# Placement of the rounding of projection weight units 6 to 8 in the ScalarE stream of the input projection

A Trainium2 kernel in raw Bass, reviewed for correctness before it was run.

## The reference

~~~python
import math
import jax
import jax.numpy as jnp
from jax import lax
import numpy as np
D_MODEL = 1024
BATCH = 1
SEQ = 1024
DEPTH = 2
DEC_BATCH = 8
DEC_SEQ = 1
PAST_LEN = 1024
PAGE_SIZE = 128
HEAD_DIM = 64
N_HEADS_EVEN = D_MODEL // HEAD_DIM
HEADS_A = N_HEADS_EVEN // 2
HEADS_B = N_HEADS_EVEN - HEADS_A
D_A = HEADS_A * HEAD_DIM
D_B = HEADS_B * HEAD_DIM
D_MIX_EVEN = D_A + D_B
P_EVEN = 3 * D_A + HEADS_A + 3 * D_B
SCALE = HEAD_DIM ** -0.5
ROPE_DIM = HEAD_DIM // 4
ROPE_THETA = 500000.0
Q_BLOCK = 128
DILATIONS = (1, 4, 16)
DIL_BAND = 128
WIN_MAX = DIL_BAND * max(DILATIONS)
CHUNK = 128
D_C = D_MODEL
C_GROUPS = 8
C_GROUP_DIM = D_C // C_GROUPS
D_FF = -(-8 * D_MODEL // (3 * 256)) * 256
N_EVEN = (DEPTH + 1) // 2
N_ODD = DEPTH // 2
NORM_EPS = 1e-6
kernel_name = 'fox_dilated_gmlp_hybrid_step'
def rms_norm(x, g):
    xf = x.astype(jnp.float32)
    y = xf * lax.rsqrt(jnp.mean(xf * xf, axis=-1, keepdims=True) + NORM_EPS)
    return (y * g.astype(jnp.float32)).astype(x.dtype)
def layer_norm(x, g, b):
    xf = x.astype(jnp.float32)
    xc = xf - jnp.mean(xf, axis=-1, keepdims=True)
    y = xc * lax.rsqrt(jnp.mean(xc * xc, axis=-1, keepdims=True) + NORM_EPS)
    return (y * g.astype(jnp.float32) + b.astype(jnp.float32)).astype(x.dtype)
def partial_rope(x, pos):
    half = ROPE_DIM // 2
    inv_freq = ROPE_THETA ** (-jnp.arange(0, ROPE_DIM, 2, dtype=jnp.float32) / ROPE_DIM)
    ang = pos.astype(jnp.float32)[:, None] * inv_freq[None, :]
    cos = jnp.cos(ang)[:, None, :]
    sin = jnp.sin(ang)[:, None, :]
    xr = x[..., :ROPE_DIM].astype(jnp.float32)
    x1, x2 = xr[..., :half], xr[..., half:]
    rot = jnp.concatenate([x1 * cos - x2 * sin, x2 * cos + x1 * sin], axis=-1).astype(x.dtype)
    return jnp.concatenate([rot, x[..., ROPE_DIM:]], axis=-1)
def even_project(h, pos, w_in, b_f, g_qa, g_ka, g_qb, g_kb):
    n, t, _ = h.shape
    z = h @ w_in
    ob = 3 * D_A + HEADS_A
    heads = lambda u, nh: u.reshape(n, t, nh, HEAD_DIM)
    qa = rms_norm(heads(z[..., 0:D_A], HEADS_A), g_qa)
    ka = rms_norm(heads(z[..., D_A:2 * D_A], HEADS_A), g_ka)
    va = heads(z[..., 2 * D_A:3 * D_A], HEADS_A)
    logf = jax.nn.log_sigmoid(z[..., 3 * D_A:ob].astype(jnp.float32) + b_f.astype(jnp.float32))
    qb = partial_rope(rms_norm(heads(z[..., ob:ob + D_B], HEADS_B), g_qb), pos)
    kb = partial_rope(rms_norm(heads(z[..., ob + D_B:ob + 2 * D_B], HEADS_B), g_kb), pos)
    vb = heads(z[..., ob + 2 * D_B:ob + 3 * D_B], HEADS_B)
    return qa, ka, va, logf, qb, kb, vb
def fox_block(q, c_q, pos_q, k, v, c_k, pos_k):
    s = jnp.einsum('nqhe,nkhe->nhqk', q, k, preferred_element_type=jnp.float32) * SCALE
    s = s + (jnp.swapaxes(c_q, 1, 2)[..., :, None] - jnp.swapaxes(c_k, 1, 2)[..., None, :])
    s = jnp.where(pos_k[None, :] <= pos_q[:, None], s, -jnp.inf)
    p = jax.nn.softmax(s, axis=-1)
    return jnp.einsum('nhqk,nkhe->nqhe', p, v.astype(jnp.float32))
def fox_attention(q, k, v, c_q, c_k, pos_q, pos_k):
    n, t, h, e = q.shape
    if t <= Q_BLOCK or t % Q_BLOCK != 0:
        return fox_block(q, c_q, pos_q, k, v, c_k, pos_k)
    nb = t // Q_BLOCK
    qb = q.reshape(n, nb, Q_BLOCK, h, e).swapaxes(0, 1)
    cb = c_q.reshape(n, nb, Q_BLOCK, h).swapaxes(0, 1)
    pb = pos_q.reshape(nb, Q_BLOCK)
    out = lax.map(lambda blk: fox_block(blk[0], blk[1], blk[2], k, v, c_k, pos_k), (qb, cb, pb))
    return out.swapaxes(0, 1).reshape(n, t, h, e)
def dilated_band_prompt(q, k, v, dil):
    n, s_len, h, e = q.shape
    band = DIL_BAND
    L = s_len // dil
    nb = -(-L // band)
    Lp = nb * band
    def sub(t):
        t = t.reshape(n, L, dil, h, e).transpose(0, 2, 1, 3, 4)
        return jnp.pad(t, ((0, 0), (0, 0), (0, Lp - L), (0, 0), (0, 0)))
    def band_keys(t):
        tp = jnp.pad(t, ((0, 0), (0, 0), (band, 0), (0, 0), (0, 0)))
        prev = tp[:, :, :Lp].reshape(n, dil, nb, band, h, e)
        cur = t.reshape(n, dil, nb, band, h, e)
        return jnp.concatenate([prev, cur], axis=3)
    qs = sub(q).reshape(n, dil, nb, band, h, e)
    kb = band_keys(sub(k))
    vb = band_keys(sub(v))
    s = jnp.einsum('ngbqhe,ngbkhe->ngbhqk', qs, kb, preferred_element_type=jnp.float32) * SCALE
    qi = jnp.arange(band)[:, None]
    ki = jnp.arange(2 * band)[None, :]
    dist = qi + band - ki
    key_ok = (jnp.arange(nb)[:, None] * band - band + jnp.arange(2 * band)[None, :]) >= 0
    valid = ((dist >= 0) & (dist <= band))[None, :, :] & key_ok[:, None, :]
    s = jnp.where(valid[:, None, :, :], s, -jnp.inf)
    m = jnp.max(s, axis=-1, keepdims=True)
    ex = jnp.exp(s - m)
    l = jnp.sum(ex, axis=-1, keepdims=True)
    out = jnp.einsum('ngbhqk,ngbkhe->ngbqhe', ex / l, vb.astype(jnp.float32))
    lse = (m + jnp.log(l))[..., 0]
    out = out.reshape(n, dil, Lp, h, e)[:, :, :L].transpose(0, 2, 1, 3, 4).reshape(n, s_len, h, e)
    lse = lse.transpose(0, 1, 2, 4, 3).reshape(n, dil, Lp, h)[:, :, :L].transpose(0, 2, 1, 3).reshape(n, s_len, h)
    return out, lse
def dilated_mixture_prompt(q, k, v):
    outs, lses = [], []
    for dil in DILATIONS:
        o, l = dilated_band_prompt(q, k, v, dil)
        outs.append(o)
        lses.append(l)
    w = jax.nn.softmax(jnp.stack(lses, axis=0), axis=0)
    return jnp.sum(w[..., None] * jnp.stack(outs, axis=0), axis=0)
def dilated_mixture_decode(q, kc, vc, pos_q, first_pos):
    j = jnp.arange(DIL_BAND + 1, dtype=jnp.int32)
    dil = jnp.array(DILATIONS, dtype=jnp.int32)
    idx = (pos_q - first_pos)[:, None, None] - dil[None, :, None] * j[None, None, :]
    valid = idx >= 0
    idxc = jnp.maximum(idx, 0)
    kg = jnp.take(kc, idxc, axis=1)
    vg = jnp.take(vc, idxc, axis=1)
    s = jnp.einsum('nthe,ntpjhe->ntphj', q, kg, preferred_element_type=jnp.float32) * SCALE
    s = jnp.where(valid[None, :, :, None, :], s, -jnp.inf)
    m = jnp.max(s, axis=-1, keepdims=True)
    ex = jnp.exp(s - m)
    l = jnp.sum(ex, axis=-1, keepdims=True)
    o = jnp.einsum('ntphj,ntpjhe->ntphe', ex / l, vg.astype(jnp.float32))
    lse = (m + jnp.log(l))[..., 0]
    w = jax.nn.softmax(lse, axis=2)
    return jnp.sum(w[..., None] * o, axis=2)
def merge_heads(oa, ob, w_out, dtype):
    n, t = oa.shape[:2]
    o = jnp.concatenate([oa.reshape(n, t, D_A), ob.reshape(n, t, D_B)], axis=-1).astype(dtype)
    return o @ w_out
def even_prompt(h, pos, proj, w_out):
    qa, ka, va, logf, qb, kb, vb = even_project(h, pos, *proj)
    c = jnp.cumsum(logf, axis=1)
    oa = fox_attention(qa, ka, va, c, c, pos, pos)
    ob = dilated_mixture_prompt(qb, kb, vb)
    return merge_heads(oa, ob, w_out, h.dtype), ka, va, logf, kb, vb
def even_sample(h, pos, proj, w_out, cache_a_k, cache_a_v, cache_a_logf, state_b_k, state_b_v, page_table, li):
    n, t, _ = h.shape
    qa, ka, va, logf, qb, kb, vb = even_project(h, pos, *proj)
    ka_past = cache_a_k[li, page_table].reshape(n, PAST_LEN, HEADS_A, HEAD_DIM)
    va_past = cache_a_v[li, page_table].reshape(n, PAST_LEN, HEADS_A, HEAD_DIM)
    lf_past = cache_a_logf[li, page_table].reshape(n, PAST_LEN, HEADS_A)
    kc = jnp.concatenate([ka_past, ka], axis=1)
    vc = jnp.concatenate([va_past, va], axis=1)
    c = jnp.cumsum(jnp.concatenate([lf_past.astype(jnp.float32), logf], axis=1), axis=1)
    pos_k = jnp.arange(PAST_LEN + t, dtype=jnp.int32)
    oa = fox_attention(qa, kc, vc, c[:, PAST_LEN:], c, pos, pos_k)
    buf_len = state_b_k.shape[2]
    kbc = jnp.concatenate([state_b_k[li], kb], axis=1)
    vbc = jnp.concatenate([state_b_v[li], vb], axis=1)
    ob = dilated_mixture_decode(qb, kbc, vbc, pos, PAST_LEN - buf_len)
    return merge_heads(oa, ob, w_out, h.dtype), ka, va, logf, kb, vb
def chunk_mix(v, w_s, b_s):
    n, t, _ = v.shape
    tp = -(-t // CHUNK) * CHUNK
    vp = jnp.pad(v, ((0, 0), (0, tp - t), (0, 0))).reshape(n, tp // CHUNK, CHUNK, C_GROUPS, C_GROUP_DIM)
    mask = jnp.tril(jnp.ones((CHUNK, CHUNK), dtype=bool))
    w = jnp.where(mask[None], w_s, 0.0)
    o = jnp.einsum('gts,ncsgd->nctgd', w, vp) + jnp.swapaxes(b_s, 0, 1)[None, None, :, :, None]
    return o.reshape(n, tp, D_C)[:, :t]
def chunk_gmlp(h, w_in, g_v, b_v, w_s, b_s, w_out):
    z = jax.nn.gelu(h @ w_in, approximate=False)
    u, v = z[..., :D_C], z[..., D_C:]
    v = layer_norm(v, g_v, b_v)
    return (u * chunk_mix(v, w_s, b_s).astype(u.dtype)) @ w_out, v
def swiglu(h, w_gate_up, w_down):
    gu = h @ w_gate_up
    return (jax.nn.silu(gu[..., :D_FF]) * gu[..., D_FF:]) @ w_down
def setup_inputs(seed: int = 0) -> dict:
    key = jax.random.key(seed)
    ks = jax.random.split(key, 32)
    n_pages = PAST_LEN // PAGE_SIZE
    n_used = DEC_BATCH * n_pages
    n_phys = (5 * n_used + 3) // 4
    buf_len = min(WIN_MAX, PAST_LEN)
    nrm = lambda k, shape, scale: jax.random.normal(k, shape, jnp.float32) * scale
    gain = lambda k, shape: 1.0 + 0.02 * jax.random.normal(k, shape, jnp.float32)
    page_table = jax.random.permutation(ks[7], n_phys)[:n_used].reshape(DEC_BATCH, n_pages).astype(jnp.int32)
    return {
        'x_prompt': nrm(ks[0], (BATCH, SEQ, D_MODEL), 1.0),
        'x_sample': nrm(ks[1], (DEC_BATCH, DEC_SEQ, D_MODEL), 1.0),
        'cache_a_k': nrm(ks[2], (N_EVEN, n_phys, PAGE_SIZE, HEADS_A, HEAD_DIM), 1.0),
        'cache_a_v': nrm(ks[3], (N_EVEN, n_phys, PAGE_SIZE, HEADS_A, HEAD_DIM), 1.0),
        'cache_a_logf': jax.nn.log_sigmoid(nrm(ks[4], (N_EVEN, n_phys, PAGE_SIZE, HEADS_A), 1.0)),
        'state_b_k': nrm(ks[5], (N_EVEN, DEC_BATCH, buf_len, HEADS_B, HEAD_DIM), 1.0),
        'state_b_v': nrm(ks[6], (N_EVEN, DEC_BATCH, buf_len, HEADS_B, HEAD_DIM), 1.0),
        'page_table': page_table,
        'norm_mix': gain(ks[8], (DEPTH, D_MODEL)),
        'norm_ffn': gain(ks[9], (DEPTH, D_MODEL)),
        'w_in_even': nrm(ks[10], (N_EVEN, D_MODEL, P_EVEN), D_MODEL ** -0.5),
        'b_forget': nrm(ks[11], (N_EVEN, HEADS_A), 0.1),
        'g_q_a': gain(ks[12], (N_EVEN, HEAD_DIM)),
        'g_k_a': gain(ks[13], (N_EVEN, HEAD_DIM)),
        'g_q_b': gain(ks[14], (N_EVEN, HEAD_DIM)),
        'g_k_b': gain(ks[15], (N_EVEN, HEAD_DIM)),
        'w_out_even': nrm(ks[16], (N_EVEN, D_MIX_EVEN, D_MODEL), D_MIX_EVEN ** -0.5),
        'w_in_c': nrm(ks[17], (N_ODD, D_MODEL, 2 * D_C), D_MODEL ** -0.5),
        'g_v_c': gain(ks[18], (N_ODD, D_C)),
        'b_v_c': nrm(ks[19], (N_ODD, D_C), 0.02),
        'w_spatial': nrm(ks[20], (N_ODD, C_GROUPS, CHUNK, CHUNK), CHUNK ** -0.5),
        'b_spatial': nrm(ks[21], (N_ODD, C_GROUPS, CHUNK), 0.02),
        'w_out_c': nrm(ks[22], (N_ODD, D_C, D_MODEL), D_C ** -0.5),
        'w_gate_up': nrm(ks[23], (DEPTH, D_MODEL, 2 * D_FF), D_MODEL ** -0.5),
        'w_down': nrm(ks[24], (DEPTH, D_FF, D_MODEL), D_FF ** -0.5),
    }
def reference(x_prompt, x_sample, cache_a_k, cache_a_v, cache_a_logf, state_b_k, state_b_v, page_table,
              norm_mix, norm_ffn, w_in_even, b_forget, g_q_a, g_k_a, g_q_b, g_k_b, w_out_even,
              w_in_c, g_v_c, b_v_c, w_spatial, b_spatial, w_out_c, w_gate_up, w_down):
    pos_p = jnp.arange(SEQ, dtype=jnp.int32)
    pos_s = PAST_LEN + jnp.arange(DEC_SEQ, dtype=jnp.int32)
    keep = min(WIN_MAX, SEQ)
    ak_p, av_p, alf_p, bk_p, bv_p = [], [], [], [], []
    ak_s, av_s, alf_s, bk_s, bv_s = [], [], [], [], []
    cv_s = []
    xp, xs = x_prompt, x_sample
    for layer in range(DEPTH):
        hp = rms_norm(xp, norm_mix[layer])
        hs = rms_norm(xs, norm_mix[layer])
        li = layer // 2
        if layer % 2 == 0:
            proj = (w_in_even[li], b_forget[li], g_q_a[li], g_k_a[li], g_q_b[li], g_k_b[li])
            yp, ka, va, lf, kb, vb = even_prompt(hp, pos_p, proj, w_out_even[li])
            ak_p.append(ka)
            av_p.append(va)
            alf_p.append(lf)
            bk_p.append(kb[:, SEQ - keep:])
            bv_p.append(vb[:, SEQ - keep:])
            ys, ka, va, lf, kb, vb = even_sample(hs, pos_s, proj, w_out_even[li], cache_a_k, cache_a_v,
                                                 cache_a_logf, state_b_k, state_b_v, page_table, li)
            ak_s.append(ka)
            av_s.append(va)
            alf_s.append(lf)
            bk_s.append(kb)
            bv_s.append(vb)
        else:
            cpar = (w_in_c[li], g_v_c[li], b_v_c[li], w_spatial[li], b_spatial[li], w_out_c[li])
            yp, _ = chunk_gmlp(hp, *cpar)
            ys, v_rows = chunk_gmlp(hs, *cpar)
            cv_s.append(v_rows)
        xp = xp + yp
        xs = xs + ys
        xp = xp + swiglu(rms_norm(xp, norm_ffn[layer]), w_gate_up[layer], w_down[layer])
        xs = xs + swiglu(rms_norm(xs, norm_ffn[layer]), w_gate_up[layer], w_down[layer])
    return (xp, xs, jnp.stack(ak_p), jnp.stack(av_p), jnp.stack(alf_p), jnp.stack(bk_p), jnp.stack(bv_p),
            jnp.stack(ak_s), jnp.stack(av_s), jnp.stack(alf_s), jnp.stack(bk_s), jnp.stack(bv_s), jnp.stack(cv_s))
_drawn_inputs = setup_inputs
def setup_inputs(seed=0):
    import zlib
    import numpy as np
    out = dict(_drawn_inputs(seed))
    spreads = {}
    factors = {'norm_ffn': 2.827,
     'g_q_a': 8.0,
     'g_k_a': 2.805,
     'g_q_b': 8.0,
     'g_k_b': 2.977,
     'g_v_c': 8.677,
     'b_v_c': 8.387,
     'b_spatial': 19.863}
    for name, (base, spread) in spreads.items():
        noise = np.random.default_rng([zlib.crc32(name.encode()), seed]).standard_normal(out[name].shape)
        drawn = base * np.exp(spread * noise) if base else spread * noise
        out[name] = jnp.asarray(drawn.astype(out[name].dtype))
    for name, factor in factors.items():
        out[name] = (out[name] * factor).astype(out[name].dtype)
    return out
~~~

## The kernel before

This version passed the check below.

Parts that the change does not touch are left out, as marked.

~~~python
from contextlib import ExitStack
import concourse.bass as bass
from concourse import mybir
ALU = mybir.AluOpType
ACT = mybir.ActivationFunctionType
AX = mybir.AxisListType.X
F32 = mybir.dt.float32
F32R = mybir.dt.float32r
BF16 = mybir.dt.bfloat16
I32 = mybir.dt.int32
P = 128
D = 1024
KT = D // P
SEQ = 1024
NS = 8
T = NS + SEQ
TT = 1 + SEQ // P
HEADS = 8
HD = 64
DH = HEADS * HD
FF = 2816
FT = FF // P
GF = 2
STEPS = FT // GF
PAGES = 8
N_PHYS = 80
EPS = 1e-6
SCALE = HD ** -0.5
NEG = -1e30
BLOCKS = [(0, NS + 3 * P), (NS + 3 * P, 3 * P), (NS + 6 * P, 2 * P)]
NB = len(BLOCKS)
RAW = 2
SPL = 6
IN_UNITS = 4
SLOTS = PAGES + 3
LW = 32
LOG = SLOTS + 1
BASE_FG, BASE_OUT = 4, 25
BASE_F0 = BASE_OUT + 8
BASE_V = BASE_F0 + 6 * STEPS
BASE_U = BASE_V + 8
BASE_OC = BASE_U + 8
BASE_F1 = BASE_OC + 8
UNITS = BASE_F1 + 6 * STEPS
# ... lines 45 to 51 left out
class Counted:
    def __init__(self, sem, start):
        self.sem, self.start = sem, start
    def wait(self, eng, value):
        if not isinstance(value, int) or value > 0:
            eng.wait_ge(self.sem, value + self.start)
def is_first(i):
    return isinstance(i, int) and i == 0
def peeled_loop(eng, count, body):
# ... lines 61 to 63 left out
def build(nc, a):
    with ExitStack() as ctx:
        used = [nc.sbuf_base]
        ctx.enter_context(nc.sbuf_tensor("arena", [P, (nc.sbuf_usable_end - nc.sbuf_base) // 4 - 16], F32))
# ... lines 68 to 75 left out
        def sem(name):
            return ctx.enter_context(nc.semaphore(name))
# ... lines 78 to 100 left out
        BW = BLOCKS[0][1]
# ... lines 102 to 104 left out
        NH = 4
        hs = [place(f"hs{j}", [P, BW]) for j in range(NH)]
        norm_end = used[0]
        NX = 4
        xs_memory = used[0]
        xs = [place(f"xs{j}", [P, D]) for j in range(NX)]
        NZ = 3
# ... lines 112 to 137 left out
        VM_LATE = place("VM_LATE", [P, 2, D])
# ... lines 139 to 144 left out
        VM_EARLY = place("VM_EARLY", [P, 6, D])
# ... lines 146 to 152 left out
        RT = place("RT", [P, KT, P])
# ... lines 154 to 158 left out
        NY = 4
# ... lines 160 to 165 left out
        KR = 6
        assert LOG == 2 * KR
        NO = 4
# ... lines 169 to 172 left out
        QT = place("QT", [P, SEQ])
# ... lines 174 to 188 left out
        PT = [[place(f"PT{h}{j}", [P, 8 - j, P]) for j in range(2)] for h in range(2)]
        O = [place(f"O{j}", [P, P]) for j in range(NO)]
        MV = place("MV", [P, DH])
# ... lines 192 to 196 left out
        L = place("L", [P, LOG, HEADS])
# ... lines 198 to 217 left out
        ps = ctx.enter_context(nc.psum_tensor("ps", [P, 8, 512], F32))
        q_prompt = nc.dram_tensor("q_prompt", (2, SEQ, DH), F32).ap()
        q_sample = nc.dram_tensor("q_sample", (2, NS, DH), F32).ap()
        c_dram = nc.dram_tensor("c_dram", (HEADS, SEQ), F32).ap()
# ... lines 222 to 234 left out
        GU = 2 * NB * GF
        HB = NB * GF
        DN = NB * KT
        ffn_sem = {k: (sem(f"ffn_{k}"), n * STEPS) for k, n in (
            ("gu_ps", GU), ("silu", HB), ("hid", HB), ("high", HB), ("low", HB), ("dn_ps", DN), ("dn_add", DN))}
        FFN = [{k: Counted(x, n * j) for k, (x, n) in ffn_sem.items()} for j in range(2)]
# ... lines 241 to 286 left out
        def split_unit(pool, n, slot, released):
# ... lines 288 to 292 left out
            pool.tensor_tensor(l[:, :], r[:, :], h[:, :].bitcast(F32), ALU.subtract).then_inc(split_done, 1)
        def round_unit(act, n):
            wait_released(act, n - SPL)
            act.wait_ge(raw_in[n % RAW], raw_value(n, n))
# ... lines 297 to 310 left out
        NORMS = [None] + [{k: Counted(x, n * j) for k, (x, n) in norm_sem.items()} for j in range(3)]
# ... lines 312 to 339 left out
            dve.reciprocal(acc_sq[b][:, 0:n], root[b % 2][:, 0:n]).then_inc(s["rstd"].sem, 1)
            s["rstd"].wait(dve, b + 1)
        def norm_scale(dve, s, g, b, m):
            c0, n = BLOCKS[b]
            u = KT * b + m
            s["low_dve" if m % 2 == 0 else "low_pool"].wait(dve, (u - NH) // 2 + 1)
            dve.scalar_tensor_tensor(hs[u % NH][:, 0:n], xT[:, m, c0:c0 + n], gains[:, g, m:m + 1], acc_sq[b][:, 0:n],
                                     ALU.mult, ALU.mult).then_inc(s["scaled"].sem, 1)
        def norm_high(act, s, b, m):
            c0, n = BLOCKS[b]
            u = KT * b + m
            s["scaled"].wait(act, u + 1)
            act.activation(Xh[:, m, c0:c0 + n], hs[u % NH][:, 0:n], ACT.Copy).then_inc(s["high"].sem, 1)
        def norm_low(eng, s, b, m):
            c0, n = BLOCKS[b]
            u = KT * b + m
            s["high"].wait(eng, u + 1)
            eng.tensor_tensor(Xl[:, m, c0:c0 + n], hs[u % NH][:, 0:n], Xh[:, m, c0:c0 + n].bitcast(F32),
                              ALU.subtract).then_inc(s["low_dve" if m % 2 == 0 else "low_pool"].sem, 1)
        def norm_apply_dve(dve, s, g, b, between=None):
            norm_rstd(dve, s, b)
            for m in range(KT):
                if between:
                    between(m)
                norm_scale(dve, s, g, b, m)
                if m >= 2 and m % 2 == 0:
                    norm_low(dve, s, b, m - 2)
            norm_low(dve, s, b, KT - 2)
        def norm_apply_act(act, s, b, between=None):
            for m in range(KT):
                if between:
                    between(m)
                norm_high(act, s, b, m)
        def norm_apply_pool(pool, s, b):
            for m in range(1, KT, 2):
                norm_low(pool, s, b, m)
        def chain(out, pairs, last=None):
            for j, (w, x) in enumerate(pairs):
                ins = nc.tensor.matmul(out, w, x, start=(j == 0), stop=(j == len(pairs) - 1))
            return ins
        def split_products(w_high, w_low, x_high, x_low):
            return [(w_high, x_high), (w_high, x_low), (w_low, x_high)]
        def unit_products(n, c0, w):
            return [pr for k in range(KT)
                    for pr in split_products(Wh[n % SPL][:, k * P:(k + 1) * P], Wl[n % SPL][:, k * P:(k + 1) * P],
                                             Xh[:, k, c0:c0 + w], Xl[:, k, c0:c0 + w])]
        z_ps, z_free, z_squared, z_sum, z_root, z_rs, z_gain, z_rope1, z_done = (
            sem(n) for n in ("z_ps", "z_free", "z_squared", "z_sum", "z_root", "z_rs", "z_gain", "z_rope1", "z_done"))
        z_out = sems("z_out", NZ)
        bf_in, f_ps, f_out, ft_ps = sem("bf_in"), sem("f_ps"), sem("f_out"), sem("ft_ps")
        ZB = 3
        NZT = 3 * TT
        def wide_products(pe, n0, s0, tt, bank, first, final):
            t0, r = token_columns(tt), token_rows(tt)
            out = ps[0:r, bank, :]
            for k in range(KT):
                if first and k % 2 == 0:
                    pe.wait_ge(split_done, n0 + k // 2 + 1)
                h = Wh[(s0 + k // 2) % SPL][:, (k % 2) * DH:(k % 2 + 1) * DH]
                l = Wl[(s0 + k // 2) % SPL][:, (k % 2) * DH:(k % 2 + 1) * DH]
                xh, xl = Xh[:, k, t0:t0 + r], Xl[:, k, t0:t0 + r]
                nc.tensor.matmul(out, xh, h, start=(k == 0), stop=False)
                nc.tensor.matmul(out, xh, l, start=False, stop=False)
                last = nc.tensor.matmul(out, xl, h, start=False, stop=(k == KT - 1))
                if final and k % 2 == 1 and k < KT - 1:
                    last.then_inc(w_used, 1)
            return last
        def forget_products(pe, b):
            c0, w = BLOCKS[b]
            if b == 0:
                pe.wait_ge(split_done, BASE_FG + 1)
            positive_wait(pe, f_out, b)
            chain(ps[:, 7, 0:w], unit_products(BASE_FG, c0, w)).then_inc(f_ps, 1)
        def input_transpose(pe, tt):
            r = token_rows(tt)
            pe.wait_ge(x_in[tt % NX], 16 * (tt // NX + 1))
            positive_wait(pe, xt_act, tt - 1)
            for m in range(KT):
                last = nc.tensor.transpose(ps[:, 3 + 2 * (tt % 2) + m // 4, m % 4 * P:m % 4 * P + r],
                                           xs[tt % NX][0:r, m * P:(m + 1) * P], ident[0:r, 0:r])
            last.then_inc(xt_ps, 1)
        X_DVE = 2
        ACT_UNITS = (6, 7, 8)
        def input_low(eng, tt):
            r, t0 = token_rows(tt), token_columns(tt)
            eng.wait_ge(x_high, tt + 1)
            eng.tensor_tensor(Xl[:, :, t0:t0 + r], hx[tt % 2][:, :, 0:r], Xh[:, :, t0:t0 + r].bitcast(F32),
                              ALU.subtract).then_inc(x_low_dve if tt < X_DVE else x_low_pool, 1)
        def input_low_wait(eng, tt):
            if 0 <= tt < X_DVE:
                eng.wait_ge(x_low_dve, tt + 1)
            elif tt >= X_DVE:
                eng.wait_ge(x_low_pool, tt - X_DVE + 1)
        def input_square(act, tt):
            r = token_rows(tt)
            act.wait_ge(x_in[tt % NX], 16 * (tt // NX + 1))
            input_low_wait(act, tt - 2)
            act.activation(hx[tt % 2][0:r, :, :].rearrange("p m t -> p (m t)"), xs[tt % NX][0:r, :], ACT.Square,
                           accum_out=ssx[0:r, tt:tt + 1]).then_inc(x_squared, 1)
        def input_copy(act, tt):
            r, t0, bank = token_rows(tt), token_columns(tt), 3 + 2 * (tt % 2)
            act.wait_ge(xt_ps, tt + 1)
            act.activation(xT[:, :, t0:t0 + r], ps[:, bank:bank + 2, :].rearrange("p b (m t) -> p (b m) t", m=4)[:, :, 0:r],
                           ACT.Copy).then_inc(xt_act, 1)
        def input_high(act, tt):
            r, t0 = token_rows(tt), token_columns(tt)
            act.wait_ge(x_scaled, tt + 1)
            act.activation(Xh[:, :, t0:t0 + r], hx[tt % 2][:, :, 0:r], ACT.Copy).then_inc(x_high, 1)
        def input_act(act, tt):
            if tt < TT:
                input_square(act, tt)
                input_copy(act, tt)
                input_high(act, tt)
            if tt == TT - 1:
                act.activation(msx[:, :], ssx[:, :], ACT.Sqrt, bias=eps[:, 0:1], scale=1.0 / D).then_inc(x_std, 1)
        def input_scale(dve, tt):
            r, t0 = token_rows(tt), token_columns(tt)
            dve.wait_ge(x_squared, tt + 1)
            dve.tensor_scalar(eps_ms[0:r, tt:tt + 1], ssx[0:r, tt:tt + 1], EPS / D, EPS * EPS, ALU.mult, ALU.add)
            dve.wait_ge(xt_act, tt + 1)
            input_low_wait(dve, tt - 2)
            dve.tensor_tensor(hx[tt % 2][:, :, 0:r], xT[:, :, t0:t0 + r], gains[:, 0, :].unsqueeze(2).to_broadcast([P, KT, r]),
                              ALU.mult).then_inc(x_scaled, 1)
        def in_pe(pe):
            def step(i):
                for c in range(3):
                    start = is_first(i) and c == 0
                    base = 4 * c + (0 if start else 1)
                    for tt in range(TT):
                        q = c * TT + tt
                        if tt == 1 and not start:
                            pe.wait_ge(z_ps, i * NZT + c * TT)
                            pe.sem_inc(w_used, 1)
                        if start:
                            input_low_wait(pe, tt)
                        positive_wait(pe, z_free, i * NZT + q - ZB + 1)
                        last = wide_products(pe, i * 12 + base, base, tt, q % ZB, tt == 0, tt == TT - 1)
                        last.then_inc(z_ps, 1)
                        if start:
                            for t in ((2, 3) if tt == 0 else (tt + 3,) if tt + 3 < TT else ()):
                                input_transpose(pe, t)
                        if is_first(i) and c == 1 and tt < NB:
                            forget_products(pe, tt)
                        if is_first(i) and c == 1 and tt == NB + 1:
                            pe.wait_ge(f_ps, NB)
                            pe.sem_inc(w_used, 1)
                            forget_transpose(pe)
                    if is_first(i) and c == 1:
                        forget_sums(pe)
            pe.wait_ge(ident_in, 16)
            for tt in range(2):
                input_transpose(pe, tt)
            peeled_loop(pe, 2, step)
            pe.wait_ge(z_ps, 2 * NZT)
            pe.sem_inc(w_used, 1)
        def forget_transpose(pe):
            pe.wait_ge(f_out, NB)
            for tt in range(TT):
                t0 = token_columns(tt)
                last = nc.tensor.transpose(ps[:, 6, tt * HEADS:(tt + 1) * HEADS], fT[:, t0:t0 + P], ident[0:HEADS, 0:HEADS])
            last.then_inc(ft_ps, 1)
        def forget_sums(pe):
            pe.wait_ge(lg, 3)
            pe.wait_ge(zero_set, 2)
            pe.wait_ge(const_in, 16 * CONSTS)
            for u in range(SEQ // P):
                last = chain(ps[0:HEADS, 3 + u // 4, (u % 4) * P:(u % 4 + 1) * P],
                             [(lft[:, t + 1, :], tri[:, :] if t == u else ones[:, :]) for t in range(u + 1)])
            last.then_inc(c_ps, 1)
        def in_store(act, i, c, tt, q):
            r = token_rows(tt)
            dst = qkv_sample[c][i] if tt == 0 else qkv_prompt[c][i, (tt - 1) * P:tt * P, :]
            act.wait_ge(z_done, i * NZT + q + 1)
            act.dma_start(dst, zt[q % NZ][0:r, :]).then_inc(z_out[q % NZ], 16)
        def in_act(act):
            def step(i):
                for c in range(3):
                    for tt in range(TT):
                        if is_first(i) and c == 0 and tt > 0:
                            input_act(act, tt + 3)
                        if is_first(i) and c == 0 and tt == TT - 1:
                            for n in ACT_UNITS:
                                round_unit(act, n)
                        q, r = c * TT + tt, token_rows(tt)
                        if c < 2:
                            n = i * 2 * TT + q
                            act.wait_ge(z_ps, i * NZT + q + 1)
                            positive_wait(act, z_sum, n - 1)
                            act.activation(zsq[q % 2][0:r, :], ps[0:r, q % ZB, :], ACT.Square).then_inc(z_squared, 1)
                        if q > 0:
                            in_store(act, i, (q - 1) // TT, (q - 1) % TT, q - 1)
                        if c < 2:
                            act.wait_ge(z_sum, n + 1)
                            positive_wait(act, z_rs, n)
                            act.activation(zstd[0:r, :], ss[0:r, :], ACT.Sqrt, bias=eps_ms[0:r, tt:tt + 1],
                                           scale=1.0 / HD).then_inc(z_root, 1)
                        if is_first(i) and c == 1 and tt == 5:
                            forget_act(act)
                in_store(act, i, 2, TT - 1, NZT - 1)
            with nc.allow_non_contiguous_dma("512-byte and longer runs"):
                for n in range(4):
                    act.dma_start(raw_first[n][:, :].rearrange("p (a b) -> p a b", a=2),
                                  rows(a["w_in_even"], 2 * n, 2, 0, DH)).then_inc(raw_in[n] if n < RAW else raw_first_in[n - RAW], 16)
            def round_first(n):
                act.wait_ge(raw_in[n] if n < RAW else raw_first_in[n - RAW], 16)
                act.activation(Wh[n][:, :], raw_first[n][:, :], ACT.Copy).then_inc(split_high, 1)
            act.wait_ge(eps_set, 2)
            input_square(act, 0)
            round_first(0)
            input_copy(act, 0)
            input_high(act, 0)
            round_first(1)
            input_square(act, 1)
            input_copy(act, 1)
            round_first(2)
            input_high(act, 1)
            round_first(3)
            input_act(act, 2)
            input_act(act, 3)
            peeled_loop(act, 2, step)
        def in_dve(dve):
            def step(i):
                for c in range(3):
                    if is_first(i) and c == 2:
                        forget_sums_out(dve)
                    for tt in range(TT):
                        if is_first(i) and c == 0 and 0 < tt < TT - 3:
                            input_scale(dve, tt + 3)
                        if is_first(i) and c == 0 and tt == TT - 1:
                            dve.wait_ge(x_std, 1)
                            dve.reciprocal(rstd[:, :], msx[:, :]).then_inc(x_rstd, 1)
                        if is_first(i) and c == 1 and 0 < tt <= NB:
                            forget_copy(dve, tt - 1)
                        if is_first(i) and c == 1 and tt == 5:
                            forget_scores(dve)
                        if is_first(i) and c == 1 and tt == 7:
                            forget_logs(dve)
                        q, r = c * TT + tt, token_rows(tt)
                        z, n = zt[q % NZ], i * 2 * TT + q
                        z3 = z[0:r, :].rearrange("p (h e) -> p h e", h=HEADS)
                        p3 = ps[0:r, q % ZB, :].rearrange("p (h e) -> p h e", h=HEADS)
                        if c == 2:
                            positive_wait(dve, z_out[q % NZ], (i * (NZT // NZ) + q // NZ) * 16)
                            dve.wait_ge(z_ps, i * NZT + q + 1)
                            dve.tensor_scalar(z[0:r, :], ps[0:r, q % ZB, :], rstd[0:r, tt:tt + 1], None, ALU.mult).then_inc(z_free, 1)
                            dve.wait_ge(z_free, i * NZT + q + 1)
                            dve.tensor_scalar(ss[0:1, 0:1], z[0:1, 0:1], 1.0, None, ALU.mult).then_inc(z_done, 1)
                            continue
                        dve.wait_ge(z_squared, n + 1)
                        positive_wait(dve, z_root, n)
                        dve.tensor_reduce(ss[0:r, :], zsq[q % 2][0:r, :].rearrange("p (h e) -> p h e", h=HEADS), AX,
                                          ALU.add).then_inc(z_sum, 1)
                        dve.wait_ge(z_root, n + 1)
                        dve.reciprocal(zrs[0:r, :], zstd[0:r, :]).then_inc(z_rs, 1)
                        positive_wait(dve, z_out[q % NZ], (i * (NZT // NZ) + q // NZ) * 16)
                        dve.wait_ge(z_rs, n + 1)
                        dve.tensor_tensor(z3, p3, zrs[0:r, :].unsqueeze(2).to_broadcast([r, HEADS, HD]),
                                          ALU.mult).then_inc(z_free, 1)
                        dve.wait_ge(z_free, i * NZT + q + 1)
                        dve.tensor_tensor(z3, z3, gqk[0:r, bass.ds(2 * i + c, 1), :].to_broadcast([r, HEADS, HD]),
                                          ALU.mult).then_inc(z_gain, 1)
                        dve.wait_ge(z_gain, n + 1)
                        C = cs[0:r, bass.ds(i, 1), tt, 0:16].to_broadcast([r, HEADS, 16])
                        S1 = cs[0:r, bass.ds(i, 1), tt, 16:24].to_broadcast([r, HEADS, 8])
                        S2_ = cs[0:r, bass.ds(i, 1), tt, 24:32].to_broadcast([r, HEADS, 8])
                        dve.tensor_tensor(rope_u[0:r], z3[:, :, 0:16], C, ALU.mult)
                        dve.tensor_tensor(rope_w[0:r, :, 0:8], z3[:, :, 8:16], S1, ALU.mult)
                        dve.tensor_tensor(rope_w[0:r, :, 8:16], z3[:, :, 0:8], S2_, ALU.mult).then_inc(z_rope1, 1)
                        dve.wait_ge(z_rope1, n + 1)
                        dve.tensor_tensor(z3[:, :, 0:16], rope_u[0:r], rope_w[0:r], ALU.add).then_inc(z_done, 1)
            dve.wait_ge(gain_in, 16)
            input_scale(dve, 0)
            input_scale(dve, 1)
            input_low(dve, 0)
            input_low(dve, 1)
            input_scale(dve, 2)
            input_scale(dve, 3)
            dve.wait_ge(const_in, 16 * CONSTS)
            peeled_loop(dve, 2, step)
        lg, lg_a = sem("lg"), sem("lg_a")
        lf_out, c_ps, c_out = sem("lf_out"), sem("c_ps"), sem("c_out")
        att_const_in, page_in, lfp_in, db_ps = sem("att_const_in"), sem("page_in"), sem("lfp_in"), sem("db_ps")
        own_in, qrep_in = sem("own_in"), sems("qrep_in", 2)
        bias_in = sems("bias_in", 3)
        v_in = sems("v_in", 3)
        kring_in = sems("kring_in", KR)
        ring_in = sems("ring_in", 6)
        qk_in = sems("qk_in", 3)
        def forget_copy(dve, b):
            c0, w = BLOCKS[b]
            dve.wait_ge(f_ps, b + 1)
            dve.tensor_copy(fT[:, c0:c0 + w], ps[0:HEADS, 7, 0:w]).then_inc(f_out, 1)
        def forget_scores(dve):
            dve.wait_ge(bf_in, 16)
            dve.wait_ge(ft_ps, 1)
            dve.wait_ge(x_rstd, 1)
            z = ps[:, 6, 0:TT * HEADS].rearrange("p (t h) -> p t h", t=TT)
            dve.tensor_tensor(lf_t[2][:, :, :], z, rstd[:, :].unsqueeze(2).to_broadcast([P, TT, HEADS]), ALU.mult).then_inc(x_rstd, 1)
            dve.wait_ge(x_rstd, 2)
            dve.tensor_tensor(lf_t[0][:, :, :], lf_t[2][:, :, :], bf[:, :].unsqueeze(1).to_broadcast([P, TT, HEADS]), ALU.add).then_inc(lg, 1)
            dve.wait_ge(lg, 1)
            dve.scalar_tensor_tensor(lf_t[1][:, :, :], lf_t[0][:, :, :], -1.0, lf_t[0][:, :, :], ALU.mult, ALU.max).then_inc(lg, 1)
        def forget_logs(dve):
            dve.wait_ge(lg_a, 2)
            dve.scalar_tensor_tensor(lft[:, :, :], lf_t[0][:, :, :], 0.0, lf_t[3][:, :, :], ALU.min, ALU.subtract).then_inc(lg, 1)
        def forget_sums_out(dve):
            dve.wait_ge(c_ps, 1)
            dve.tensor_scalar(cneg[:, :], ps[0:HEADS, 3:5, :].rearrange("p a b -> p (a b)"), -1.0 / SCALE, None,
                              ALU.mult).then_inc(lg, 1)
        def forget_dve(dve):
            count = [4]
            def done(ins):
                count[0] += 1
                ins.then_inc(lg, 1)
                return count[0]
            dve.wait_ge(z_ps, 2 * NZT)
            dve.tensor_tensor(ustr[:, :], ones[:, :], tri[:, :], ALU.subtract)
            n = done(dve.tensor_tensor(lnd[:, :, :], lft[0:NS, 0, :].unsqueeze(1).to_broadcast([NS, NS, HEADS]),
                                       ident[0:NS, 0:NS].unsqueeze(2).to_broadcast([NS, NS, HEADS]), ALU.mult))
            dve.memset(L[:, :, :], 0.0)
            dve.wait_ge(db_ps, 1)
            dve.wait_ge(lf_out, 32)
            dve.memset(Lp[:, :, :], 0.0).then_inc(lp_zero, 1)
            dve.memset(Ls[:, :, :], 1.0)
            dve.tensor_copy(ident16[:, :], ident[:, :])
            dve.tensor_scalar(above16[:, :], tri[:, :], -1.0, -NEG, ALU.add, ALU.mult).then_inc(lp_zero, 1)
            inner = ps[:, 2, :].rearrange("p (s g h) -> p s g h", s=NS, g=PAGES)
            total = ps[:, 3, :].rearrange("p (s g h) -> p s g h", s=NS, g=PAGES)
            n = done(dve.tensor_scalar(acc[0][:, :, :], ps[:, 4, 0:NS * HEADS].rearrange("p (s h) -> p s h", s=NS),
                                       1.0, None, ALU.mult))
            for j, g in enumerate(reversed(range(PAGES))):
                dve.wait_ge(lg, n)
                dve.tensor_tensor(dbias[:, :, g, :], inner[:, :, g, :], acc[j % 2][:, :, :], ALU.add)
                n = done(dve.tensor_tensor(acc[(j + 1) % 2][:, :, :], total[:, :, g, :], acc[j % 2][:, :, :], ALU.add))
            dve.wait_ge(lg, n)
        def forget_act(act):
            act.wait_ge(lg, 2)
            act.activation(lf_t[2][:, :, :], lf_t[1][:, :, :], ACT.Exp, scale=-1.0).then_inc(lg_a, 1)
            act.wait_ge(lg_a, 1)
            act.activation(lf_t[3][:, :, :], lf_t[2][:, :, :], ACT.Ln, bias=1.0).then_inc(lg_a, 1)
        def forget_pe(pe):
            pe.wait_ge(lfp_in, 16 * NS * PAGES)
            pe.wait_ge(lg, 5)
            pe.wait_ge(z_free, 2 * NZT)
            flat = lfp[:, :, :].rearrange("p g h -> p (g h)")
            nc.tensor.matmul(ps[:, 2, :], ustr[:, :], flat, start=True, stop=True)
            nc.tensor.matmul(ps[:, 3, :], ones[:, :], flat, start=True, stop=True)
            nc.tensor.matmul(ps[:, 4, 0:NS * HEADS], ones[0:NS, :], lnd[:, :, :].rearrange("p s h -> p (s h)"),
                             start=True, stop=True).then_inc(db_ps, 1)
        def pages_sp(sp, part):
            if part == 0:
                sp.dma_start(pt[:, :], a["page_table"].rearrange("s g -> (s g)").rearrange("(o n) -> o n", o=1)).then_inc(page_in, 16)
                sp.wait_ge(page_in, 16)
            n = NS * PAGES // 4
            with nc.allow_non_contiguous_dma("eight values a token"):
                with sp.Fori(part * n, (part + 1) * n) as g:
                    page = sp.value_load(pt[0:1, bass.ds(g, 1)], min_val=0, max_val=N_PHYS - 1)
                    sp.dma_start(lfp[:, bass.ds(g, 1), :], a["cache_a_logf"][0, bass.ds(page, 1)].rearrange("o t h -> t o h")).then_inc(lfp_in, 16)
        def forget_store(sp):
            sp.wait_ge(lg, 3)
            with nc.allow_non_contiguous_dma("eight values a token"):
                sp.dma_start(a["logf_prompt"].rearrange("(t p) h -> p t h", p=P), lft[:, 1:TT, :]).then_inc(lf_out, 16)
                sp.dma_start(a["logf_sample"], lft[0:NS, 0, :]).then_inc(lf_out, 16)
            sp.wait_ge(lg, 4)
            sp.dma_start(c_dram, cneg[:, :]).then_inc(c_out, 16)
        def load_qk(sp, n):
            positive_wait(sp, qk_ps, n - 2)
            it, g = divmod(n, 4)
            grp, cols = it // 4, slice(it % 4 * P, (it % 4 + 1) * P)
            rows = slice((6 - 2 * g) * P, (8 - 2 * g) * P)
            with nc.allow_non_contiguous_dma("512-byte runs"):
                for x, src in enumerate((q_prompt, a["k_prompt"])):
# ... lines 712 to 731 left out
        PAIRS = 8
        NUNIT = 8 * PAIRS
        QK_AT = {0: 0, 2: 1, 4: 2, 5: 3}
        PARTS = [(512, 1024), (256, 512), (0, 256)]
        DCH = 10
        SAMPLE_FIRST, SAMPLE_EVERY = 3, 7
        TURN_AT, SPREAD_AT, SUM_AT, PAGES_AT, DILATED_AT = 6, 7, 8, 8, 9
# ... lines 739 to 840 left out
        MROWS = (P, 3 * LW)
        VALUE_ORDER = [0, 1, 2, 3, 4, 5, 6, 7, 9, 10, 11]
# ... lines 843 to 1190 left out
        ATT_DONE = (osamp, 2 * NS + 2)
        HALF = KT // 2
        ORDER_NARROW = [(b, m) for m in range(HALF) for b in range(NB)] + [(b, m) for b in range(NB) for m in range(HALF, KT)]
# ... lines 1194 to 1278 left out
        GATES = [("gu", t, b, half) for t in range(GF) for b in range(NB) for half in range(2)]
        DOWNS = [[("dn", b, m, 0) for m in range(KT)] for b in range(NB)]
        BLOCK_GATES = [[("gu", t, b, half) for t in range(GF) for half in range(2)] for b in range(NB)]
        MIDDLE_STEP = GATES + DOWNS[0] + DOWNS[1] + DOWNS[2]
        FIRST_STEP = BLOCK_GATES[0] + BLOCK_GATES[1] + BLOCK_GATES[2] + DOWNS[0] + DOWNS[1] + DOWNS[2]
        LAST_STEP = BLOCK_GATES[0] + BLOCK_GATES[1] + DOWNS[0] + BLOCK_GATES[2] + DOWNS[1] + DOWNS[2]
        BY_T = [(t, b) for t in range(GF) for b in range(NB)]
        BY_BLOCK = [(t, b) for b in range(NB) for t in range(GF)]
        def ffn_pe(pe, f, base, norm, bank_free, after, between):
            def step(i, is_last):
                jobs = FIRST_STEP if is_first(i) else LAST_STEP if is_last else MIDDLE_STEP
                hidden = BY_BLOCK if by_block(i) else BY_T
                def consumed(p):
# ... lines 1292 to 1296 left out
                for p, (kind, x, y, half) in enumerate(jobs):
                    if p >= 6:
                        consumed(p - 6)
                    elif is_first(i):
                        bank_free(p)
                    else:
                        f["dn_add"].wait(pe, i * DN - 5 + p)
                    if kind == "gu":
                        t, b = x, y
                        c0, w = BLOCKS[b]
                        n = 2 * t + half
                        if is_first(i) and n == 0:
                            norm_ready(pe, norm, b)
                        if b == 0:
                            pe.wait_ge(split_done, base + i * 6 + n + 1)
                        chain(ps[:, p % 6, 0:w], unit_products(base + n, c0, w)).then_inc(f["gu_ps"].sem, 1)
                    else:
# ... lines 1314 to 1319 left out
                        chain(ps[:, p % 6, 0:w],
                              [pr for t in range(GF)
                               for pr in split_products(wh(base + 4 + t)[:, m * P:(m + 1) * P], wl(base + 4 + t)[:, m * P:(m + 1) * P],
                                                        Hh[:, t, c0:c0 + w], Hl[:, t, c0:c0 + w])]).then_inc(f["dn_ps"].sem, 1)
                    if is_first(i) and p == 0:
                        norm_total(pe, norm, NB - 1, NB * KT)
                    if after and is_last and p == len(BLOCK_GATES[0]) * 2 + KT:
# ... lines 1327 to 1329 left out
        def ffn_act(act, f, base, after, after_first):
            nxt = base + 6 * STEPS
            def step(i, is_last):
# ... lines 1333 to 1372 left out
                norm_root(act, after, 0)
                round_unit(act, nxt)
                def inner(m):
                    if m == 2:
                        high(4)
                        round_unit(act, nxt + 1)
                    if m == 4:
                        silu(5)
                        round_unit(act, nxt + 2)
                    if m == 6:
                        high(5)
                        round_unit(act, nxt + 3)
                    if m == 7:
                        square(1, 0)
# ... lines 1387 to 1397 left out
        def ffn_dve(dve, f, after, g, after_first, after_add):
            def step(i, is_last):
# ... lines 1400 to 1410 left out
                def add(b, m):
                    c0, w = BLOCKS[b]
                    q = b * KT + m
                    jobs = FIRST_STEP if is_first(i) else LAST_STEP if is_last else MIDDLE_STEP
                    f["dn_ps"].wait(dve, i * DN + q + 1)
                    x = xT[:, m, c0:c0 + w]
                    dve.tensor_tensor(x, ps[:, jobs.index(("dn", b, m, 0)) % 6, 0:w], x, ALU.add).then_inc(f["dn_add"].sem, 1)
                if not is_last:
                    for k in range(HB):
                        hide(k)
                    if is_first(i):
                        after_first()
                    for b in range(NB):
# ... lines 1424 to 1486 left out
        G = {n: sem(n) for n in names.split()}
        V_TILES = [1, 2, 3, 0, 4, 5, 6, 7, 8]
        V_BANKS = 6
# ... lines 1490 to 1497 left out
        def mixing_pe(i, is_last, p):
            pe = nc.tensor
            if is_first(i) and p == GU - 1:
                pe.wait_ge(G["g_in"], 16)
                NORMS[1]["root"].wait(pe, NB)
                for g in range(KT):
                    last = nc.tensor.transpose(ps[:, 6 + g // 4, (g % 4) * P:(g % 4 + 1) * P], wsp[:, g * P:(g + 1) * P], ident[:, :])
                    if g % 4 == 3:
                        last.then_inc(G["wt_ps"], 1)
            if is_first(i) and p == GU + KT - 1:
                pe.wait_ge(G["wt_done"], 2)
                pe.wait_ge(G["g_in2"], 32)
# ... lines 1510 to 1682 left out
        FIN = ((fin_lo, fin_act), (fin_hi, fin_dve))
# ... lines 1684 to 1716 left out
        FIN_AT = [(1, 1), (1, 3), (1, 5), (1, 7), (2, 3), (2, 5), (2, 7)]
        CONSTS = 11
        block = ctx.enter_context(nc.Block())
        @block.sync
        def _(sp):
# ... lines 1722 to 1751 left out
            def project(i):
                for c in range(3):
                    for j in range(IN_UNITS):
                        if is_first(i) and c == 0:
                            continue
                        n = 1 + 4 * c + j
                        src = a["w_in_even"][2 * j * P:(2 * j + 2) * P, bass.ds(i * (3 * DH + HEADS) + c * DH, DH)]
                        load_unit(sp, i * 12 + n, n, src.rearrange("(k p) n -> p k n", p=P), 2)
                        if is_first(i) and n in (10, 12):
                            pages_sp(sp, (n - 10) // 2)
                        if not is_first(i) and n in (4, 8):
                            pages_sp(sp, 1 + n // 4)
            project(0)
# ... lines 1765 to 1785 left out
        def _(pool):
# ... lines 1787 to 1792 left out
            for tt in range(X_DVE, TT):
                input_low(pool, tt)
                if tt in (4, 6):
                    split_ahead(pool, BASE_FG + (tt - 4) // 2)
            for n in ACT_UNITS:
                remainder_unit(pool, n)
            def project(i):
                for n in range(1, 13):
                    if not is_first(i) or n > ACT_UNITS[-1]:
                        split_unit(pool, i * 12 + n, n, lambda: positive_wait(pool, w_used, i * 12 + n - SPL + 1))
            peeled_loop(pool, 2, project)
# ... lines 1804 to 1881 left out
def kernel(**inputs):
# ... lines 1883 to 1892 left out
    a = {n: nc.dram_tensor(f"in_{n}", v.shape, mybir.dt.from_np(v.dtype), kind="ExternalInput").ap() for n, v in arrays.items()}
# ... lines 1894 to 1896 left out
    for n, shape in outs.items():
        a[n] = nc.dram_tensor(f"out_{n}", shape, F32, kind="ExternalOutput").ap()
# ... lines 1899 to 1908 left out
~~~

## The change

ScalarE rounds weight units 6, 7 and 8 of the first input projection to their high parts, and Pool then forms the remainders. The change issues this rounding one token tile earlier, at tile `TT - 2`. It comes after that tile's square and the previous tile's store, and before its square root. ScalarE then rounds while VectorE reduces the squares, so the next column group's weights should be ready sooner for TensorE.

~~~diff
--- before.py
+++ after.py
@@ -516,19 +516,19 @@
                 for c in range(3):
                     for tt in range(TT):
                         if is_first(i) and c == 0 and tt > 0:
                             input_act(act, tt + 3)
-                        if is_first(i) and c == 0 and tt == TT - 1:
-                            for n in ACT_UNITS:
-                                round_unit(act, n)
                         q, r = c * TT + tt, token_rows(tt)
                         if c < 2:
                             n = i * 2 * TT + q
                             act.wait_ge(z_ps, i * NZT + q + 1)
                             positive_wait(act, z_sum, n - 1)
                             act.activation(zsq[q % 2][0:r, :], ps[0:r, q % ZB, :], ACT.Square).then_inc(z_squared, 1)
                         if q > 0:
                             in_store(act, i, (q - 1) // TT, (q - 1) % TT, q - 1)
+                        if is_first(i) and c == 0 and tt == TT - 2:
+                            for n in ACT_UNITS:
+                                round_unit(act, n)
                         if c < 2:
                             act.wait_ge(z_sum, n + 1)
                             positive_wait(act, z_rs, n)
                             act.activation(zstd[0:r, :], ss[0:r, :], ACT.Sqrt, bias=eps_ms[0:r, tt:tt + 1],
~~~

## The check

The check is the build for the chip, then a run in the instruction-level simulator with its race detector on. The run must end, and the outputs must be finite and agree with the reference within bounds. The ways it can end:

A. it passes
B. a data race: two accesses to the same memory (SBUF, PSUM or DRAM) that nothing orders, a PSUM bank conflict among them
C. a semaphore race: a wait that different increments can meet, or an increment or clear that is not ordered with a wait and can change what the wait sees
D. deadlock or hang: instructions wait on each other for ever, whether the build finds the cycle, the simulator stops, or the run times out
E. NaN or inf turns up in an output or on the way
F. wrong values: finite, but they differ from the reference by more than the check allows
G. a read of memory that was never written or still holds another tile's data, or an access out of bounds
H. the build refuses the kernel: no space, an operand or instruction that the hardware rules do not allow, or a check of the builder such as low-precision accumulation
I. the chip stops the program with an error

## The review, before the run

Only ScalarE's program order in `in_act.step` changes, so the questions are what the moved rounding waits for, and what now waits behind it. Here TT = 9, so the block runs at c = 0, tt = 7, q = 7 of the peeled trip i = 0.

**Weight slots.** Units 6, 7 and 8 reuse slots 0, 1 and 2 (SPL = 6), which hold units 0 to 2. Those are released by `last.then_inc(w_used, 1)` in the `final` pass, which is TensorE's q = 8. That pass needs `z_free` >= 8 - 3 + 1 = 6, which VectorE's q = 5 supplies. It also needs `x_low_pool` >= 7, from Pool's `input_low(8)`. ScalarE issued `input_act(8)` at tt = 5, so neither condition depends on the square root of q = 7. The rounding itself can start. The writes to `Wh` stay ordered after TensorE's reads by `w_used`.

**Raw buffers.** Unit 8 shares a raw buffer with unit 6, so its load follows Pool's `remainder_unit(6)`, which follows ScalarE's rounding of 6. By then Pool is past its `input_low` loop. There is no cycle here, and the order of rounding is unchanged.

**Store before the block.** `in_store` for q = 6 needs `z_done` >= 7. VectorE can deliver it, because the square root of q = 6 was issued in the previous iteration. Safe.

**PSUM.** q = 7 uses bank 1. TensorE reuses it at q = 10, only after `z_free` >= 8. Safe.

**Waits after the block.** This is the place that deserves the least trust. The first `if c < 2:` sets `n = i * 2 * TT + q`, so n = 7. The second `if c < 2:` uses that same n in `act.wait_ge(z_sum, n + 1)` and `positive_wait(act, z_rs, n)`. The moved block now sits between the two, and its loop is `for n in ACT_UNITS:`. A Python loop variable belongs to the enclosing function, so n is 8 when the loop ends.

In the old position the loop ran before n was assigned in that iteration, so the shared name was harmless.

The emitted waits at q = 7 therefore become `z_sum` >= 9 and `z_rs` >= 8, where >= 8 and >= 7 were meant. Tracing the two engines:

- ScalarE has issued square roots for q = 0 to 6, so `z_root` = 7. It has squared q = 0 to 7, so `z_squared` = 8. It now waits for `z_sum` >= 9.
- VectorE at q = 7 sees `z_squared` >= 8 and `z_root` >= 7, and reduces, so `z_sum` = 8. It then stops at `dve.wait_ge(z_root, n + 1)`, which is 8.
- The eighth `z_root` increment is on the square root behind ScalarE's wait. The ninth `z_sum` increment is VectorE's reduction for q = 8. That lies behind VectorE's wait, and it also needs the square of q = 8, which ScalarE has not issued.

No other code shown increments `z_sum` or `z_root`, so the two engines wait on each other for ever. Even without the first wait, `z_rs` >= 8 would block, since the eighth reciprocal itself waits for `z_root` >= 8.

TensorE finishes q = 8 and q = 9, then stops at q = 10 on `z_free` >= 8 with the count at 7. Pool and the loads then stall on `w_used` and `split_done`.

The emitted code has no operand or shape that the build would reject. All accesses before the stall keep their old ordering, so a race or a bad value is unlikely to be reported first. The second loop trip and c = 1 are unaffected, because the block is guarded by `is_first(i) and c == 0`; the run does not get that far.

A 2%, B 1%, C 1%, D 94%, E 0.5%, F 0.5%, G 0.5%, H 0.3%, I 0.2%.

Forecast: D.

## The result

The version deadlocked.

~~~text
DeadlockException: Deadlock detected!
simulate(): machine quiescent with 41 timeline(s) still parked — deadlock:
  core 0 I-14421: parked on SemWait { wait: SyncWait { sync_type: semaphore, id: 144, ant_name: Some("z_sum"), wait_mode: sem_ge_imm, wait_value: Some(9), wait_reg: None }, receive_overhead_ns: 4 }
  core 0 I-16974: parked on SemWait { wait: SyncWait { sync_type: semaphore, id: 145, ant_name: Some("z_root"), wait_mode: sem_ge_imm, wait_value: Some(8), wait_reg: None }, receive_overhead_ns: 7 }
  core 0 I-16976: parked on DeviceAcquire { device: Engine { engine: DVE, component: WAIT_STAGE }, role: OTHER, parts: DeviceParts { mask: 65535, mode: 0 } }
  core 0 I-283: parked on SemWait { wait: SyncWait { sync_type: semaphore, id: 122, ant_name: Some("split_done"), wait_mode: sem_ge_imm, wait_value: Some(11), wait_reg: None }, receive_overhead_ns: 0 }
  core 0 I-2857: parked on SemWait { wait: SyncWait { sync_type: semaphore, id: 123, ant_name: Some("w_used"), wait_mode: sem_ge_imm, wait_value: Some(5), wait_reg: None }, receive_overhead_ns: 8 }
  core 0 I-4504: parked on DeviceAcquire { device: Engine { engine: PE, component: WAIT_STAGE }, role: OTHER, parts: DeviceParts { mask: 65535, mode: 0 } }
  core 0 I-4504: parked on SemWait { wait: SyncWait { sync_type: semaphore, id: 142, ant_name: Some("z_free"), wait_mode: sem_ge_imm, wait_value: Some(8), wait_reg: None }, receive_overhead_ns: 29 }
  core 0 I-4505: parked on DeviceAcquire { device: Engine { engine: PE, component: WAIT_STAGE }, role: OTHER, parts: DeviceParts { mask: 65535, mode: 0 } }
  core 0 I-4506: parked on DeviceAcquire { device: Engine { engine: PE, component: WAIT_STAGE }, role: OTHER, parts: DeviceParts { mask: 65535, mode: 0 } }
  core 0 I-4507: parked on DeviceAcquire { device: Engine { engine: PE, component: WAIT_STAGE }, role: OTHER, parts: DeviceParts { mask: 65535, mode: 0 } }
  core 0 I-4508: parked on DeviceAcquire { device: Engine { engine: PE, component: WAIT_STAGE }, role: OTHER, parts: DeviceParts { mask: 65535, mode: 0 } }
  core 0 I-4509: parked on DeviceAcquire { device: Engine { engine: PE, component: WAIT_STAGE }, role: OTHER, parts: DeviceParts { mask: 65535, mode: 0 } }
  core 0 I-4510: parked on DeviceAcquire { device: Engine { engine: PE, component: WAIT_STAGE }, role: OTHER, parts: DeviceParts { mask: 65535, mode: 0 } }
  core 0 I-4511: parked on DeviceAcquire { device: Engine { engine: PE, component: WAIT_STAGE }, role: OTHER, parts: DeviceParts { mask: 65535, mode: 0 } }
  core 0 I-4515: 
~~~

## The repair

A later version passed the same check. Against the failing version:

~~~diff
--- before.py
+++ after.py
@@ -520,20 +520,20 @@
                         q, r = c * TT + tt, token_rows(tt)
                         if c < 2:
                             n = i * 2 * TT + q
                             act.wait_ge(z_ps, i * NZT + q + 1)
                             positive_wait(act, z_sum, n - 1)
                             act.activation(zsq[q % 2][0:r, :], ps[0:r, q % ZB, :], ACT.Square).then_inc(z_squared, 1)
                         if q > 0:
                             in_store(act, i, (q - 1) // TT, (q - 1) % TT, q - 1)
                         if is_first(i) and c == 0 and tt == TT - 2:
-                            for n in ACT_UNITS:
-                                round_unit(act, n)
+                            for unit in ACT_UNITS:
+                                round_unit(act, unit)
                         if c < 2:
                             act.wait_ge(z_sum, n + 1)
                             positive_wait(act, z_rs, n)
                             act.activation(zstd[0:r, :], ss[0:r, :], ACT.Sqrt, bias=eps_ms[0:r, tt:tt + 1],
                                            scale=1.0 / HD).then_inc(z_root, 1)
                         if is_first(i) and c == 1 and tt == 5:
                             forget_act(act)
                 in_store(act, i, 2, TT - 1, NZT - 1)
             with nc.allow_non_contiguous_dma("512-byte and longer runs"):
~~~

## Why

The fault is a reused Python variable. In `in_act.step`, the first `if c < 2:` sets `n = i * 2 * TT + q`. The second `if c < 2:` uses that `n` in `act.wait_ge(z_sum, n + 1)` and `positive_wait(act, z_rs, n)`. The change places `for n in ACT_UNITS:` between them, and after the loop `n` is 8, the last of `(6, 7, 8)`.

With TT = 9, the block runs at i = 0, c = 0, tt = TT - 2 = 7, so q = 7 and the intended `n` is 7. ScalarE should wait for `z_sum` >= 8 and `z_rs` >= 7. It is built to wait for 9 and 8. In the old position the loop ran before `n` was assigned in the same iteration, so the shared name did no harm.

The code order for q = 7 is as follows.

- ScalarE: the square (`z_squared` = 8), the store of q = 6, the three roundings, the wait `z_sum` >= 9, the wait `z_rs` >= 8, then the square root that makes `z_root` 8.
- VectorE: the waits `z_squared` >= 8 and `z_root` >= 7, the reduction that makes `z_sum` 8, the wait `z_root` >= 8, then the reciprocal and the multiply that makes `z_free` 8. The reduction that would make `z_sum` 9 belongs to q = 8 and comes later.

ScalarE's wait stands before the eighth `z_root`, and VectorE's wait for that `z_root` stands before the ninth `z_sum`. Neither can move. These are the message's two key lines: `z_sum` with `wait_value: Some(9)` and `z_root` with `wait_value: Some(8)`.

A correct program also contains waits for `z_sum` >= 9, at q = 8 and in `positive_wait(act, z_sum, n - 1)` at q = 10. The pair of parked waits excludes both. ScalarE would reach either only after issuing the square root of q = 7, and VectorE would then not be parked on `z_root` >= 8.

The other named parks follow from the code:

- `z_free` >= 8 on PE is `i * NZT + q - ZB + 1` at q = 10; the count stands at 7.
- `w_used` >= 5 fits Pool's `positive_wait(pool, w_used, i * 12 + n - SPL + 1)` at i = 0, n = 10. The fifth increment is TensorE's `pe.sem_inc(w_used, 1)` at c = 1, tt = NB + 1, behind q = 10.
- `split_done` >= 11 needs unit 10, which Pool has not split. Its waiter is probably a weight load, but `load_unit` is left out above.

The repair renames the loop variable: `for unit in ACT_UNITS:` and `round_unit(act, unit)`. `n` stays 7, so the waits return to 8 and 7, both of which VectorE supplies before it needs the eighth square root. This is a cure: the waits now name the values the data depends on, and no synchronisation is removed. The rounding stays at tt = TT - 2, and that version passed. The new placement is therefore not the fault, and neither are the reuse of `Wh` slots 0 to 2 or the raw buffers.

The evidence does not show whether the earlier placement saves any time. The message is cut off, and its two key lines do not name their engines; the assignment to ScalarE and VectorE comes from the code.

## On a chip

It would also hang a chip, because the wrong wait values are built into ScalarE's instruction stream and no timing can satisfy them. This rests on the code and on the Trainium skill's page "Debugging Trainium Hangs", which lists unsatisfiable semaphore waits as a cause of kernel hangs; no run on a chip is shown.

## The review in hindsight

The review was right in letter and cause. The deciding step was to follow one name across the inserted block: "The second `if c < 2:` uses that same n", followed by "A Python loop variable belongs to the enclosing function, so n is 8 when the loop ends."

It then turned the stray value into wait numbers at q = 7 and counted the increments on both engines: `z_sum` stops at 8 and `z_root` at 7. The tool reported exactly the waits it predicted, `z_sum` >= 9 and `z_root` >= 8, and also TensorE's `z_free` >= 8. It predicted the stalls on `w_used` and `split_done` as well, without their values.

It first closed the more obvious suspicion, that the rounding might wait on something behind it in ScalarE's own order. The repaired version, which keeps the placement and passes, bears that out. No real flaw stands out in the argument.

## What to carry to other kernels

When a block moves inside a function that generates instructions, list every Python name it assigns, loop variables included, and look for later reads of those names that expect an earlier value. A name clash there need not raise a Python error; it can change the wait values built into the program. Recompute the semaphore waits after the moved block with real numbers for the trip in which it runs, and check that each wait's last increment does not lie behind the wait itself.
